# A change to a kernel

A Trainium2 kernel in raw Bass. Each change is traced through the code before it is run; then its result is given, and at the end why.

## The inputs

From the reference program:

~~~python
D_MODEL = 1024
BATCH = 1
SEQ = 256
DEPTH = 2
N_A_LAYERS = DEPTH // 2
N_B_LAYERS = DEPTH - N_A_LAYERS
HEAD_DIM = 64
A_HEADS = D_MODEL // (2 * HEAD_DIM)
A_VDIM = 2 * HEAD_DIM
A_QK_WIDTH = A_HEADS * 2 * HEAD_DIM
A_V_WIDTH = A_HEADS * A_VDIM
B_HEADS = D_MODEL // HEAD_DIM
B_WIDTH = B_HEADS * HEAD_DIM
FFN_HIDDEN = 256 * ((8 * D_MODEL // 3 + 255) // 256)
BLOCK_Q = 128
NUM_BUCKETS = 32
MAX_DISTANCE = 128
N_MOD = 9
EPS = 1e-6
DEPTH_2 = 1
N_MEM = 256
SC_WIDTH = D_MODEL
SC_KERNEL = 3
CF_WIDTH = D_MODEL
CF_KERNEL = 31
XA_HEADS = 4
XA_HEAD_DIM = D_MODEL // XA_HEADS
PEER_HEADS = 8
PEER_NKEYS = 128
PEER_TOPK = 16
PEER_QDIM = 256
PEER_HALF = PEER_QDIM // 2
PEER_EXPERTS = PEER_NKEYS * PEER_NKEYS
PEER_CHUNK = 128
IN_COLS = 3 * SC_WIDTH + 2 * CF_WIDTH + 2 * D_MODEL
_drawn_inputs = setup_inputs
def setup_inputs(seed=0):
    out = dict(first_inputs(seed))
    for name, value in second_inputs(seed + 1).items():
        if name != "x":
            out[name + "_2"] = value
    return out
def setup_inputs(seed=0):
    import zlib
    import numpy as np
    out = dict(_drawn_inputs(seed))
    spreads = {}
    factors = {'norm_g': 3.036,
     'a_lambda': 4.542,
     'a_subln_g': 3.97,
     'kv_ada_b': 3.365,
     'kv_norm_g': 4.913,
     'cf_b_pw1_2': 4.069,
     'cf_conv_b_2': 2.688,
     'cf_ln_g_2': 3.91,
     'cf_ln_b_2': 4.441,
     'cf_b_pw2_2': 3.095,
     'norm_xa_g_2': 8.0,
     'norm_mem_g_2': 7.204,
     'final_norm_g_2': 8.036,
     'norm_peer_g_2': 8.0,
     'peer_u_2': 2.673}
    for name, (base, spread) in spreads.items():
        noise = np.random.default_rng([zlib.crc32(name.encode()), seed]).standard_normal(out[name].shape)
        drawn = base * np.exp(spread * noise) if base else spread * noise
        out[name] = __import__('jax').numpy.asarray(drawn.astype(out[name].dtype))
    for name, factor in factors.items():
        out[name] = (out[name] * factor).astype(out[name].dtype)
    return out
~~~

## The kernel

This version passes the check below. Parts that the changes do not touch are left out, as marked.

~~~python
import math
from contextlib import ExitStack
import numpy as np
import concourse.bass as bass
from concourse import mybir
F32 = mybir.dt.float32
F32R = mybir.dt.float32r
U32 = mybir.dt.uint32
ACT = mybir.ActivationFunctionType
ALU = mybir.AluOpType
AX = mybir.AxisListType
P = 128
D = 1024
DC = D // P
SEQ = 256
# ... lines 16 to 18 left out
HD = 64
A_HEADS = D // (2 * HD)
B_HEADS = D // HD
# ... lines 22 to 27 left out
PH, NK, TK = 8, 128, 16
# ... lines 29 to 37 left out
ADA_TILES = 80
PAIR = 4 * P
DIRECT = 3
MOD_L0, MOD_KV, MOD_L1 = 0, 72, 88
# ... lines 42 to 46 left out
N_MEM, N_FINAL, N_MIX, N_XA, N_PEER = 7, 8, 9, 10, 11
RING = 3
OUT_BANKS = (0, 1, 2, 3, 5, 6)
BANKS = len(OUT_BANKS)
BODY = 6
TILE = DC * 2 * P
# ... lines 53 to 70 left out
LIN = {}
# ... lines 72 to 84 left out
        ln = Linear()
        ln.name, ln.tiles, ln.width = name, tiles, width
        ln.tile0, ln.chunk0, ln.unit0 = len(TILE_UNIT), len(FREE), unit
# ... lines 88 to 105 left out
        ln.unit_end, ln.freed_a, ln.freed_d = unit, counts["a"], counts["d"]
        LIN[name] = ln
# ... lines 108 to 117 left out
RAW_TILES = 2
WIDE = SEQ + 2
RSET = {n: 8 * k for k, n in enumerate([1, 2, 3, 5, 6, N_XA, N_PEER])}
SHIFTED = (1, 2, 3, 5, 6)
EIGHTH = (1, 5)
# ... lines 123 to 142 left out
def summed(q):
    return q + 1 if q < DIRECT else q
# ... lines 145 to 150 left out
        self.eng, self.sem, self.n, self.i, self.step = eng, sem, 0, None, 0
    def __call__(self, ins, lag=0):
# ... lines 153 to 157 left out
        self.i, self.step, self.start = i, step, self.n
# ... lines 159 to 164 left out
def build_program(nc, a, out):
    ctx = ExitStack()
    with ctx:
        def sb(name, shape, dt=F32):
            return ctx.enter_context(nc.sbuf_tensor(name, shape, dt))
        def sem(name):
            return ctx.enter_context(nc.semaphore(name))
        arena_at = (nc.sbuf_base + 31) // 32 * 32
        KF = 1024
        RAW_AT, WH_AT, WL_AT = 0, 6 * KF, 12 * KF
        EXT = DC * WIDE
        MOD_AT, HH_AT, HL_AT = 18 * KF, 22 * KF, 22 * KF + EXT
# ... lines 177 to 179 left out
        X_AT = VS_AT + EXT
        WORK_AT = X_AT + 2 * KF
        ARENA = WORK_AT + 14 * KF
        sb("arena", [P, ARENA])
        def place(name, at_, n, dt=F32, parts=P):
            assert at_ + n <= ARENA
            return nc.alloc_sbuf_tensor_at(name, [parts, n], dt, offset=arena_at + 4 * at_)
        def three(t, k):
            return t[:, :].rearrange("p (a b) -> p a b", a=k)
        raw = place("raw", RAW_AT, RING * TILE)
# ... lines 190 to 200 left out
        mod_ring = place("mod_ring", MOD_AT, 2 * TILE)
# ... lines 202 to 218 left out
        HHX = three(place("HHX", HH_AT, EXT, F32R), DC)
        HLX = three(place("HLX", HL_AT, EXT, F32R), DC)
        EHX = three(place("EHX", KS_AT, EXT, F32R), DC)
        ELX = three(place("ELX", VS_AT, EXT, F32R), DC)
        RAWS = {1: (HHX, HLX), 5: (HHX, HLX), 2: (EHX, ELX), 3: (EHX, ELX), 6: (EHX, ELX), N_XA: (HHX, HLX), N_PEER: (HHX, HLX)}
# ... lines 224 to 227 left out
        GUH = three(place("GUH", WORK_AT, FC * SEQ, F32R), FC)
        GUL = three(place("GUL", WORK_AT + FC * SEQ, FC * SEQ, F32R), FC)
# ... lines 230 to 236 left out
        root_one = sb("root_one", [P, SEQ + 1])
# ... lines 238 to 241 left out
        mask = sb("mask", [P, SEQ])
# ... lines 243 to 255 left out
        subk = mod_acc[:, 0, 0:2 * NK].rearrange("p (a n) -> p a n", a=2)
# ... lines 257 to 273 left out
        TX = wk(12288, 4 * WIDE, 4, WIDE)
        QT = wk(0, 2048, DC, SEQ)
        KT = wk(2048, 2048, DC, SEQ)
        V = wk(4096, 2048, TT, D)
        OT = wk(6144, 2048, DC, SEQ)
        LG = wk(8192, 1024, 2, 2, SEQ)
        EX = (wk(9216, 1024, 2, 2, SEQ), wk(12288, 1024, 2, 2, SEQ))
# ... lines 281 to 287 stand in the diff
        CV = wk(2064, DC * VP, DC, VP)
        C3 = wk(4352, 2048, DC, SEQ)
        Z = wk(6400, 2048, DC, SEQ)
        SG = wk(8448, 2048, DC, SEQ)
        CG = wk(10496, 2048, DC, SEQ)
# ... lines 293 to 308 left out
        MEM = three(place("MEM", MOD_AT + TILE, DC * SEQ), DC)
# ... lines 310 to 316 left out
        AI = mr(128, None, U32)
        BI = mr(128, None, U32)
# ... lines 319 to 330 left out
        ps = ctx.enter_context(nc.psum_tensor("ps", [P, 8, 512], F32))
# ... lines 332 to 349 left out
        def slot(ring_, g, width=None):
            lo = (g % RING) * TILE
# ... lines 352 to 364 left out
        sub_loaded = sem("sub_loaded")
# ... lines 366 to 372 left out
        decay_loaded = sem("decay_loaded")
        mem_loaded = sem("mem_loaded")
# ... lines 375 to 390 left out
        mods_ready = sem("mods_ready")
# ... lines 392 to 407 left out
        units_done = sem("units_done")
        freed = {"a": sem("freed_by_scalar"), "d": sem("freed_by_vector")}
        scores_done = sem("scores_done")
        logits_ready = sem("logits_ready")
# ... lines 412 to 432 left out
        raw_hi = sem("raw_hi")
        raw_lo = sem("raw_lo")
        raw_scaled = sem("raw_scaled")
        raw_read = sem("raw_read")
# ... lines 437 to 467 left out
        def _(sp):
            sp.dma_start(table[0:NB, :], a["rel_bias"]).then_inc(small_loaded, 16)
            sp.dma_start(onehot[:, :], a["onehot"]).then_inc(small_loaded, 16)
            sp.dma_start(lamp[:, :], a["a_lambda"].partition_broadcast(P).rearrange("q a n -> q (a n)")).then_inc(small_loaded, 16)
            sp.dma_start(fgate_b[:, :], a["fgate_b"]).then_inc(small_loaded, 16)
            sp.dma_start(prm[:, :], a["prm"]).then_inc(prm_loaded, 16)
            sp.dma_start(X[:, :, :], a["xT"]).then_inc(x_loaded, 16)
            sp.wait_ge(acc_ready, 1)
            def tiles(name, t0=0, n=None, i=None):
                ln = LIN[name]
                for t in range(t0, t0 + (ln.tiles if n is None else n)):
                    g = ln.tile0 + t
                    if g >= RING:
                        low_wait(sp, g - RING, i)
                    if name in ("x_k0", "x_k1"):
                        src = a["x_k"][t + 2 * (name == "x_k1")]
                        sp.dma_start(slot(raw, g), src).then_inc(w_loaded[g % RING], 16)
                        continue
                    src = a[name][t] if i is None else a[name][bass.ds(i * BODY + t, 1)].rearrange("a p f -> (a p) f")
                    sp.dma_start(slot(raw, g), src).then_inc(w_loaded[g % RING], 16)
            def ffn(w_in, w_out):
                tiles(w_in, 0, RING)
                with sp.Fori(0, 3) as i:
                    tiles(w_in, RING, BODY, i)
                tiles(w_in, 21, 1)
                tiles(w_out)
            ffn("f00_in", "f00_out")
            for name in ("a_q", "a_k", "a_v", "a_o"):
                tiles(name)
            ffn("f01_in", "f01_out")
            tiles("s_k")
            tiles("s_v")
            ffn("f10_in", "f10_out")
            tiles("b_q")
            tiles("b_o")
            sp.wait_ge(mods_ready, summed(ADA_TILES // 2 - 1))
            sp.dma_start(subk[:, :, :], a["subkT"]).then_inc(sub_loaded, 16)
            sp.dma_start(MEM, a["memT"]).then_inc(mem_loaded, 16)
            ffn("f11_in", "f11_out")
            for name in ("x_k0", "mix_a", "mix_g", "x_k1", "x_v", "mix_b", "sc_out", "cf_out", "mix_out", "x_q", "x_o"):
                tiles(name)
            tiles("pq", 0, 3)
            sp.wait_ge(units_done, LIN["x_o"].unit_end)
            for t in range(TT):
                sp.dma_start(HTOK[:, t, :], a["norm_peer_row"].partition_broadcast(P).rearrange("q a n -> q (a n)")
                             ).then_inc(gpeer_loaded, 16)
            tiles("pq", 3, 5)
            sp.dma_start(gfin, a["final_norm_g"].partition_broadcast(P).rearrange("q a n -> q (a n)")).then_inc(gfin_loaded, 16)
            for t in range(TT):
                for c in range(2):
                    sp.wait_ge(yo_ready, 2 * t + c + 1)
                    sp.dma_start(out[t][:, c * 512:(c + 1) * 512], XTOK[:, t, c * 512:(c + 1) * 512]).then_inc(out_written, 16)
            sp.wait_ge(out_written, 32 * TT)
        @block.gpsimd
        def _(pool):
# ... lines 523 to 531 left out
            def split(g, i=None):
                if g < N_TILES and LOW[g][0] == "p":
                    pool.wait_ge(hi_ready, at(i, BODY, g + 1))
                    nc.gpsimd.tensor_tensor(slot(w_lo, g), slot(raw, g), f32(slot(w_hi, g)), ALU.subtract
                                            ).then_inc(low["p"], 1)
# ... lines 537 to 561 left out
            def hidden(n, w_in, w_out, nxt):
                def one(j, i=None):
                    split(LIN[w_in].tile0 + j + 2, i)
                    pool.wait_ge(hidden_hi, at(i, BODY, FC * n + j + 1))
                    if i is None:
                        lo, hi = GUL[:, j, :], GUH[:, j, :]
                    else:
                        lo, hi = (g_[:, bass.ds(i * BODY + j, 1), :].rearrange("p a n -> p (a n)") for g_ in (GUL, GUH))
                    nc.gpsimd.tensor_tensor(lo, graw[:, j % 2, :], f32(hi), ALU.subtract).then_inc(hidden_lo, 1)
# ... lines 571 to 585 left out
            pool.wait_ge(units_done, LIN["f10_out"].unit_end)
            pool.wait_ge(presum_ready, PRESUM[5])
            pool.wait_ge(f_ready, 1)
            nc.gpsimd.dma_start(f_line.rearrange("a (h n) -> (a h) n", h=B_HEADS), f_neg[:, :]).then_inc(f_written, 16)
            pool.wait_ge(f_written, 16)
            nc.gpsimd.dma_start(decay.rearrange("p h n -> p (h n)"), f_line.partition_broadcast(P).rearrange("q a n -> q (a n)")
                                ).then_inc(decay_loaded, 16)
# ... lines 593 to 604 left out
            def gather(n):
# ... lines 606 to 613 left out
                if n in (6, 9, 11):
                    pool.wait_ge(units_done, CHUNK_UNIT[pq.chunk0 + 2 * {6: 5, 9: 6, 11: 7}[n] + 1])
# ... lines 616 to 627 left out
        def _(pe):
            mm, turn = nc.tensor.matmul, nc.tensor.transpose
            def freed_wait(q, i):
                if i is None:
                    e, n = FREE[q - BANKS]
                    pe.wait_ge(freed[e], n)
                    return
                e, n = FREE[q - BANKS + 2 * BODY]
                pe.wait_ge(freed[e], i * BODY + (n - BODY))
# ... lines 637 to 643 left out
            def tile_wait(g, i=None):
                low_wait(pe, g, i)
            def wparts(g):
                k = DC if TILE_WIDTH[g] == TILE else WO_K
                return [slot(r, g).rearrange("p (k n) -> p k n", k=k) for r in (w_hi, w_lo)]
            def feat_tile(name, t, i=None, mid=None, new=None, raw=False):
                ln = LIN[name]
                g = ln.tile0 + t
                tile_wait(g, i)
# ... lines 653 to 655 left out
                if new is not None and t == (RAW_TILES if raw else 0):
                    hi_sem, lo_sem, n0 = (eh_ready, el_ready, ESET[new]) if second else (hh_ready, hl_ready, SET[new])
                    for part in range(2):
                        for m in range(2):
                            q = ln.chunk0 + 2 * t + m
                            if part == 0:
                                freed_wait(q, i)
# ... lines 663 to 668 left out
                            if part == 1:
                                last.then_inc(units_done, 1)
                    return
                for m in range(2):
                    q = ln.chunk0 + 2 * t + m
                    freed_wait(q, i)
                    if m == 1 and mid is not None:
                        mid()
                    o = ps[:, OUT_BANKS[q % BANKS], 0:SEQ]
                    wk_ = lambda u, k: w[u][:, k, m * P:(m + 1) * P]
# ... lines 679 to 712 stand in the diff
                tile_wait(g)
                w = wparts(g)
                hi, lo = RAWS[n]
                wide = WIDE if n in SHIFTED else SEQ
                outs = [ps[:, OUT_BANKS[(ln.chunk0 + 2 * t + m) % BANKS], 0:wide] for m in range(2)]
                for m in range(2):
                    freed_wait(ln.chunk0 + 2 * t + m, None)
                for k in range(DC):
                    if t == 0:
                        pe.wait_ge(raw_hi, RSET[n] + k + 1)
                    for m in range(2):
                        for u in range(2):
                            mm(outs[m], w[u][:, k, m * P:(m + 1) * P], hi[:, k, 0:wide], start=(k == 0 and u == 0), stop=False)
                    if t == 0:
                        pe.wait_ge(raw_lo, RSET[n] + k + 1)
                    for m in range(2):
# ... lines 729 to 734 stand in the diff
                ln = LIN[name]
                g = ln.tile0 + t
                tile_wait(g)
                w = wparts(g)
                src = (EH, EL) if name == "x_v" else (HH, HL)
                for m in range(TT):
                    q = ln.chunk0 + TT * t + m
                    freed_wait(q, None)
                    if m == 1 and mid is not None:
                        mid()
                    product(ps[:, OUT_BANKS[q % BANKS], 0:2 * P], lambda u, k: w[u][:, k, :],
                            lambda u, k: src[u][:, k, m * P:(m + 1) * P], 0, DC, True, True, left=True
                            ).then_inc(units_done, 1)
            def mod_sum(q, i=None):
                pe.wait_ge(acc_ready, at(i, 2, summed(q)))
                if q >= 1:
                    pe.wait_ge(mods_ready, at(i, 2, summed(q) - 1))
                for m in range(4):
                    last = mm(ps_mod[:, m:m + 1], mod_acc[:, q % 2, m * P:(m + 1) * P], ones[:, 0:1],
                              start=True, stop=True)
                last.then_inc(modsum_ready, 1)
            def norm_sum(n, ks=range(DC)):
                for k in ks:
                    if n in PRESUM and 0 < k < PRE:
                        continue
                    if n in PRESUM and k == 0:
                        pe.wait_ge(presum_ready, PRESUM[n])
                    pe.wait_ge(squares_ready, 8 * RANK[n] + k + 1)
                    last = mm(ps_norm, ones[:, :], SQ[:, k, :], start=(k == 0), stop=(k == DC - 1))
                    if k == DC - 1:
                        last.then_inc(sumsq_ready, 1)
            def ffn(f, w_in, w_out, new, nxt, ada, raw_n=None):
                ln = LIN[w_in]
                more = ada is not None
                raw = raw_n is not None
# ... lines 770 to 773 left out
                pe.wait_ge(freed["a"], FREE[ln.chunk0][1] - 1)
                pe.wait_ge(freed["d"], FREE[ln.chunk0 + 1][1] - 1)
                with pe.Fori(0, 3) as i:
                    for t in range(t0, t0 + BODY):
                        q = {2: 0, 5: 1}.get(t - t0)
                        feat_tile(w_in, t, i=i, new=new, raw=raw,
                                  mid=(lambda: mod_sum(ada // 2 + q, i)) if more and q is not None else None)
# ... lines 781 to 783 left out
                lo = LIN[w_out]
                for t in range(16):
                    g = lo.tile0 + t
                    tile_wait(g)
                    m, half = t // 2, t % 2
                    q = lo.chunk0 + m
                    if half == 0:
                        freed_wait(q, None)
# ... lines 792 to 794 left out
                    product(ps[:, OUT_BANKS[q % BANKS], 0:SEQ], lambda u, k: w[u][:, k - WO_K * half, :],
                            lambda u, k: (GUH, GUL)[u][:, k, :], WO_K * half, WO_K * (half + 1), half == 0, half == 1
                            ).then_inc(units_done, 1)
# ... lines 798 to 801 left out
            def residual(name, new, nxt):
                for t in range(4):
                    feat_tile(name, t, new=new)
            def attention(kind):
# ... lines 806 to 809 left out
                def scores(s):
                    c = s - s0
                    for qt in range(TT):
# ... lines 813 to 815 left out
                        elif s:
                            pe.wait_ge(logits_ready, u - 1)
# ... lines 818 to 887 left out
            mm(ps[0:A_HEADS, OUT_BANKS[0], :], table[:, :], onehot, start=True, stop=True).then_inc(units_done, 8)
# ... lines 889 to 893 left out
            for m in range(4):
                for k in range(DC):
                    w = mod_ring[:, (k // 4) * TILE:(k // 4 + 1) * TILE].rearrange("p (k n) -> p k n", k=4)
                    last = mm(ps_direct[:, m:m + 1], w[:, k % 4, m * P:(m + 1) * P], c_act[:, k:k + 1],
                              start=(k == 0), stop=(k == DC - 1))
            last.then_inc(direct_ready, 1)
# ... lines 900 to 914 stand in the diff
            pe.wait_ge(attn_ready, STEP_END["A"])
            pe.wait_ge(sub_root, 3)
            residual("a_o", "attA", 2)
            ffn(1, "f01_in", "f01_out", "n2", 3, 36, raw_n=2)
            raw_tile("s_k", 0, 3, mid=lambda: norm_sum(3))
            raw_tile("s_k", 1, 3, mid=lambda: mod_sum(27))
            for t in range(2, 4):
                feat_tile("s_k", t, new="n3", raw=True)
# ... lines 923 to 928 left out
            tile_wait(ln.tile0 + 3)
            w = wparts(ln.tile0 + 3)
            for m in range(TT):
                freed_wait(ln.chunk0 + 6 + m, None)
            for k in range(DC):
                for m in range(TT):
                    last = product(ps[:, OUT_BANKS[(ln.chunk0 + 6 + m) % BANKS], 0:2 * P], lambda u, k: w[u][:, k, :],
                                   lambda u, k: (HH, HL)[u][:, k, m * P:(m + 1) * P], k, k + 1, k == 0, k == DC - 1, left=True)
                    if k == DC - 1:
                        last.then_inc(units_done, 1)
# ... lines 939 to 955 stand in the diff
            feat_tile("x_k0", 1, mid=lambda: norm_sum(N_MIX))
            for t in range(16):
                feat_tile("mix_a", t, new="n8")
            for t in range(8):
                feat_tile("mix_g", t)
            for t in range(2):
                feat_tile("x_k1", t)
# ... lines 963 to 990 left out
            def head_scores(h):
                e, n = FREE[LIN["pq"].chunk0 + 2 * h + 1]
                pe.wait_ge(freed[e], n)
                for t in range(TT):
# ... lines 995 to 1000 left out
                    if h == 0 and t == 0:
                        pe.wait_ge(sub_loaded, 16)
# ... lines 1003 to 1049 left out
        def _(act):
            step = Chain(act, act_step)
            f = nc.scalar.activation
            def split(g, i=None):
                if g >= N_TILES:
                    return
                act.wait_ge(w_loaded[g % RING], at(i, 16 * BODY // RING, 16 * (g // RING + 1)))
                if g >= RING:
                    act.wait_ge(units_done, at(i, 2 * BODY, TILE_UNIT[g - RING]))
                f(slot(w_hi, g), slot(raw, g), ACT.Copy).then_inc(hi_ready, 1)
            def preload(func):
                f(act_scratch[:, :], eps[:, :], func)
            def load_mod(n, i=None):
                if n >= 10:
                    act.wait_ge(mod_eaten, at(i, 4, eaten(n - 2)))
                src = a["ada"][n] if i is None else a["ada"][bass.ds(i * 4 + n, 1)].rearrange("a p f -> (a p) f")
                act.dma_start(mod_ring[:, (n % 2) * TILE:(n % 2 + 1) * TILE], src).then_inc(mod_loaded[n % 2], 16)
# ... lines 1067 to 1070 left out
            def raw_start(n):
                hi = RAWS[n][0]
# ... lines 1073 to 1085 left out
            def residual(name, nxt):
                ln = LIN[name]
                preload(ACT.Sqrt)
                for t in range(4):
                    split(ln.tile0 + t + 2)
                    if t == 0 and nxt in SHIFTED:
                        raw_start(nxt)
                    if t:
                        for k in (2 * t - 2, 2 * t - 1):
                            raw_high(nxt, k, FREE[ln.chunk0 + k][1])
                            square(nxt, k, FREE[ln.chunk0 + k][1])
                for k in (6, 7):
                    raw_high(nxt, k, FREE[ln.chunk0 + k][1])
                for k in (6, 7):
                    square(nxt, k, FREE[ln.chunk0 + k][1])
# ... lines 1101 to 1143 left out
            def ffn(n, w_in, w_out, nxt, ada, raw_n=None):
                ln = LIN[w_in]
                more = ada is not None
                raw = raw_n is not None
# ... lines 1148 to 1188 left out
                lo = LIN[w_out]
# ... lines 1190 to 1210 left out
            def exps(s):
                par = s % 2
                kind = STEPS[s][0]
                for qt in range(TT):
                    act.wait_ge(logits_ready, 2 * s + qt + 1)
                    if s >= 2:
                        act.wait_ge(probs_ready, 2 * s + qt - 3)
# ... lines 1218 to 1231 left out
            def attention(kind):
                s0, s1 = STEP0[kind], STEP_END[kind]
                def output(s):
# ... lines 1235 to 1239 left out
                    else:
                        f(OT[:, c, :], ps[:, 0, 0:SEQ], ACT.Copy).then_inc(attn_ready, 1)
# ... lines 1242 to 1272 left out
            for n in (0, 6, 1, 7, 2, 3, 4, 5):
                if n < 6:
                    act.dma_start(first_tile(n), a["ada"][n]).then_inc(first_loaded[n], 16)
                else:
                    act.dma_start(mod_ring[:, (n % 2) * TILE:(n % 2 + 1) * TILE], a["ada"][n]).then_inc(mod_loaded[n % 2], 16)
# ... lines 1278 to 1282 left out
            act.wait_ge(units_done, 8)
            f(bias_row, ps[0:A_HEADS, OUT_BANKS[0], :], ACT.Copy).then_inc(line_ready, 1)
# ... lines 1285 to 1297 left out
            ffn(0, "f00_in", "f00_out", 1, 8)
            split(LIN["a_q"].tile0 + 2)
            norm_root(1)
            shift_high("n1", 1)
            split(LIN["a_q"].tile0 + 3)
# ... lines 1303 to 1310 stand in the diff
                        raw_take(1, t, q, QT[:, q, :]).then_inc(freed["a"], 1)
                    else:
# ... lines 1313 to 1323 stand in the diff
            for c in range(3, DC):
                sub_high(c)
            residual("a_o", 2)
            split(LIN["f01_in"].tile0 + 2)
            norm_root(2)
            shift_high("n2", 2)
            ffn(1, "f01_in", "f01_out", 3, 36, raw_n=2)
# ... lines 1331 to 1334 left out
            f(fgate_hi[:, :], col("fgate_w", 0, DC * B_HEADS), ACT.Copy).then_inc(fgate_high, 1)
# ... lines 1336 to 1348 left out
            ffn(2, "f10_in", "f10_out", 5, 56)
            split(LIN["b_q"].tile0 + 2)
            norm_root(5)
            shift_high("n5", 5)
            split(LIN["b_q"].tile0 + 3)
# ... lines 1354 to 1361 stand in the diff
                        raw_take(5, t, q, QTH[:, q, :]).then_inc(qh_ready, 1)
                    else:
# ... lines 1364 to 1369 stand in the diff
            norm_root(6)
            shift_high("n6", 6)
            ffn(3, "f11_in", "f11_out", N_FINAL, None, raw_n=6)
            norm_root(N_FINAL)
# ... lines 1374 to 1380 left out
            def begin_taps(c):
                act.wait_ge(freed["d"], FREE[LIN["mix_a"].chunk0 + 4 * c + 3][1])
# ... lines 1383 to 1385 left out
            for c in range(DC):
# ... lines 1387 to 1389 left out
                if c >= 2:
                    act.wait_ge(freed["d"], FREE[LIN["mix_a"].chunk0 + 4 * (c - 2) + 3][1])
# ... lines 1392 to 1408 left out
            def short_high(k):
                act.wait_ge(freed["d"], FREE[LIN["mix_b"].chunk0 + k][1])
# ... lines 1411 to 1429 left out
            act.wait_ge(units_done, LIN["mix_b"].unit_end)
# ... lines 1431 to 1439 left out
            def merged_high(k):
                act.wait_ge(freed["d"], FREE[LIN["cf_out"].chunk0 + k][1])
# ... lines 1442 to 1514 left out
        def _(dve):
            step = Chain(dve, dve_step)
            v = nc.vector
            def split(g, i=None):
                if g < N_TILES and LOW[g][0] == "v":
                    dve.wait_ge(hi_ready, at(i, BODY, g + 1))
                    v.tensor_tensor(slot(w_lo, g), slot(raw, g), f32(slot(w_hi, g)), ALU.subtract
                                    ).then_inc(low["v"], 1)
            def mod_acc_tile(n, i=None):
                s, h = n // 2 % 2, n % 2
                if n < 6:
                    dve.wait_ge(first_loaded[n], 16)
                    w = first_tile(n)
                else:
                    dve.wait_ge(mod_loaded[h], at(i, 32, 16 * (n // 2 - 2)))
                    w = mod_ring[:, h * TILE:(h + 1) * TILE]
                w = w.rearrange("p (k n) -> p k n", k=4)
                if h:
                    step.sync()
                    dve.wait_ge(mod_eaten, at(i, 4, eaten(n - 1)))
                for j in range(4):
                    k = 4 * h + j
                    acc = mod_acc[:, 2 if k % 2 else s, :]
                    if k == 1 and n >= 2:
                        dve.wait_ge(acc_ready, at(i, 2, summed(n // 2 - 1)))
                    if k < 2:
                        ins = v.tensor_scalar(acc, w[:, j, :], c_act[:, k:k + 1], None, ALU.mult)
                    else:
                        ins = v.scalar_tensor_tensor(acc, w[:, j, :], c_act[:, k:k + 1], acc, ALU.mult, ALU.add)
                    if j < 3:
                        step(ins, lag=1)
                    else:
                        ins.then_inc(mod_eaten, 1)
                if h:
                    step.sync()
                    dve.wait_ge(mod_eaten, at(i, 4, eaten(n)))
                    v.tensor_tensor(mod_acc[:, s, :], mod_acc[:, s, :], mod_acc[:, 2, :], ALU.add
                                    ).then_inc(acc_ready, 1)
            def mod_take(q, i=None):
                dve.wait_ge(modsum_ready, at(i, 2, summed(q)))
                if i is None:
                    dst, b = mods[:, 4 * q:4 * q + 4], col("ada_b", 4 * q, 4)
                else:
                    dst = mods[:, bass.ds(i * 8 + 4 * q, 4)]
                    b = prm[:, bass.ds(i * 8 + (COL["ada_b"] + 4 * q), 4)]
                v.tensor_tensor(dst, ps_mod[:, 0:4], b, ALU.add).then_inc(mods_ready, 1)
# ... lines 1561 to 1584 left out
            def raw_begin(n, mods_done):
                g, m0 = NORMS[n]
                dve.wait_ge(mods_ready, summed((mods_done - 1) // 2))
                if n not in EIGHTH:
                    v.scalar_tensor_tensor(gain[:, :], mods[:, m0 + 8:m0 + 16], 1.0, prm[:, g:g + 8],
                                           ALU.add, ALU.mult).then_inc(raw_gain, 1)
                else:
                    step(v.scalar_tensor_tensor(gain[:, :], mods[:, m0 + 8:m0 + 16], 1.0, prm[:, g:g + 8],
                                                ALU.add, ALU.mult))
                    v.tensor_scalar(eighth[:, :], gain[:, :], 0.125, None, ALU.mult).then_inc(raw_gain, 1)
                dve.wait_ge(raw_gain, SHIFTED.index(n) + 1)
            def raw_low(n, k):
                g, m0 = NORMS[n]
                hi, lo = RAWS[n]
                dve.wait_ge(raw_hi, RSET[n] + k + 1)
# ... lines 1600 to 1603 left out
                v.scalar_tensor_tensor(lo[:, k, 0:SEQ], X[:, k, :], gk, f32(hi[:, k, 0:SEQ]), ALU.mult, ALU.subtract
                                       ).then_inc(raw_lo, 1)
            def raw_out(name, q):
                q = LIN[name].chunk0 + q
                dve.wait_ge(units_done, CHUNK_UNIT[q])
# ... lines 1609 to 1615 left out
            def take(name, q, op):
                q = LIN[name].chunk0 + q
                dve.wait_ge(units_done, CHUNK_UNIT[q])
                assert FREE[q][0] == "d"
                op(ps[:, OUT_BANKS[q % BANKS], 0:SEQ]).then_inc(freed["d"], 1)
            def ffn(n, w_in, w_out, gate0, nxt, ada, raw_n=None, begin=None):
                ln = LIN[w_in]
                more = ada is not None
                raw = raw_n is not None
                t0 = RAW_TILES if raw else 0
                def slot_(t, i=None):
# ... lines 1627 to 1634 left out
                    dve.wait_ge(units_done, at(i, 2 * BODY, CHUNK_UNIT[q]))
# ... lines 1636 to 1639 left out
                if raw:
                    split(ln.tile0 + 3)
                    raw_scale(w_in, raw_n, {2: "n2", 6: "n6"}[raw_n])
                    for t in range(RAW_TILES):
# ... lines 1644 to 1647 left out
                        v.scalar_tensor_tensor(graw[:, t % 2, :], TX[:, 2 * t + 1, 0:SEQ], TX[:, 2 * t + 1, SEQ:SEQ + 1], silu[:, t % 2, :],
                                               ALU.add, ALU.mult).then_inc(freed["d"], 1)
# ... lines 1650 to 1658 left out
                dve.wait_ge(mods_ready, summed((ada + (11 if raw else 13) if more else ADA_TILES - 1) // 2))
# ... lines 1660 to 1662 left out
                lo = LIN[w_out]
                for m in range(DC):
# ... lines 1665 to 1674 left out
                    if not more and m in (3, 4):
                        for k in range(4 * (m - 3), 4 * (m - 2)):
                            dve.wait_ge(eh_ready, ESET["n9k"] + k + 1)
                            v.tensor_tensor(EL[:, k, :], MEM[:, k, :], f32(EH[:, k, :]), ALU.subtract).then_inc(el_ready, 1)
                    if more and m in (3, 5):
                        mod_take(ada // 2 + 7 + (m - 3) // 2)
                    take(w_out, m, lambda p: v.scalar_tensor_tensor(
                        X[:, m, :], p, half_gate[:, m:m + 1], X[:, m, :], ALU.mult, ALU.add))
                    if nxt in RSET and m:
                        raw_low(nxt, m - 1)
# ... lines 1685 to 1693 stand in the diff
                    for q in (2 * t, 2 * t + 1):
                        if gate0 is None:
                            take(name, q, lambda p: v.tensor_tensor(X[:, q, :], p, X[:, q, :], ALU.add))
                        else:
                            take(name, q, lambda p: v.scalar_tensor_tensor(
# ... lines 1699 to 1713 stand in the diff
                    if s:
                        dve.wait_ge(exp_ready, u - 1)
                    if kind == "X":
                        v.reduce_max(nmax[:, par, 2 * qt:2 * qt + 2], ps_s[qt][:, :, 0:SEQ], axis=AX.X, negate=True
                                     ).then_inc(logits_ready, 1)
                        continue
                    nk = SEQ if qt == 1 else P
                    for m in range(2):
# ... lines 1722 to 1728 stand in the diff
                    last.then_inc(logits_ready, 1)
            def probs(s):
                kind, c = STEPS[s]
                par = s % 2
# ... lines 1733 to 1739 left out
                if kind == "A":
# ... lines 1741 to 1743 left out
                    for qt, nk in ((0, P), (1, SEQ)):
                        if qt:
                            dve.wait_ge(dve_step, step.n)
                        v.scalar_tensor_tensor(PR[:, qt, 0, 0:nk], EX[par][:, qt, 1, 0:nk], r[:, 2 * qt + 1:2 * qt + 2],
                                               PR[:, qt, 0, 0:nk], ALU.mult, ALU.add).then_inc(probs_ready, 1)
# ... lines 1749 to 1762 left out
            def attention(kind):
                s0, s1 = STEP0[kind], STEP_END[kind]
                logits(s0)
                for s in range(s0, s1):
                    if s + 1 < s1:
                        logits(s + 1)
                    if kind == "B" and s - s0 + 3 < DC:
                        key_low(s - s0 + 3)
                    probs(s)
                    if kind == "A" and s - s0 >= 4:
                        sub_norm(s - s0 - 4)
# ... lines 1774 to 1802 left out
            step(v.tensor_scalar(lam_vec[:, 1:2], lam_vec[:, 1:2], -LAM_INIT, None, ALU.add))
            step(v.tensor_copy(lam_vec[:, 3:4], lam_vec[:, 1:2]))
            ffn(0, "f00_in", "f00_out", MOD_L0 + 16, 1, 8, begin=lambda: raw_begin(1, 20))
            split(LIN["a_q"].tile0 + 2)
            norm(1, X, "n1", 24)
            split(LIN["a_q"].tile0 + 3)
# ... lines 1809 to 1830 stand in the diff
            for c in range(4, DC):
                sub_norm(c)
            raw_begin(2, 36)
            residual("a_o", 2, MOD_L0 + 40)
            split(LIN["f01_in"].tile0 + 2)
            norm(2, X, "n2", 36)
            ffn(1, "f01_in", "f01_out", MOD_L0 + 64, 3, 36, raw_n=2, begin=lambda: raw_begin(3, 44))
# ... lines 1838 to 1863 left out
                take("s_v", 2 * t + 1, lambda p: v.tensor_copy(VS[:, 1, t * 256:(t + 1) * 256], p))
            low4(DC - 1)
            dve.wait_ge(fz_ln, 1)
            step(v.tensor_scalar(f_z[:, :], f_z[:, :], 0.0, None, ALU.min))
# ... lines 1868 to 1883 stand in the diff
                        v.scalar_tensor_tensor(QTL[:, q, :], TX[:, q, 0:SEQ], TX[:, q, SEQ:SEQ + 1], f32(QTH[:, q, :]),
                                               ALU.add, ALU.subtract).then_inc(freed["d"], 1)
# ... lines 1886 to 1901 stand in the diff
            split(LIN["mix_a"].tile0)
            for q in range(2):
                take("x_k0", q, lambda p: v.tensor_copy(KTX[:, q, :], p))
            v.memset(U[:, :, 0:SCK - 1], 0.0)
# ... lines 1906 to 1911 left out
            def convolution():
                for c in range(DC):
# ... lines 1914 to 1929 left out
                    v.tensor_tensor(Z[:, c, :], Z[:, c, :], SQ[:, c, :], ALU.add).then_inc(conv_done, 1)
# ... lines 1931 to 2070 left out
            def choose(t, h):
                hp2 = slice(2 * h, 2 * h + 2)
                g = t * PH + h
                cs, cg = slice(h * TK, (h + 1) * TK), slice(g * TK, (g + 1) * TK)
# ... lines 2075 to 2078 left out
                hi = post(v.tensor_scalar(AI[:, cs], fp, 4, None, ALU.logical_shift_right))
                lo = post(v.tensor_scalar(BI[:, cs], fp, TK - 1, None, ALU.bitwise_and))
# ... lines 2081 to 2142 left out
            def finish(t):
                dve.wait_ge(yroot_ready, t + 1)
                step(v.reciprocal(YS[:, 2 + t:3 + t], YS[:, t:t + 1]))
                for c in range(2):
                    cs = slice(c * 512, (c + 1) * 512)
# ... lines 2148 to 2235 left out
    a["a_q"], a["a_k"], a["a_v"] = (tiles(qkv[:, n * D:(n + 1) * D]) for n in range(3))
    a["a_o"] = tiles(x["a_w_o"][0])
    a["s_k"], a["s_v"] = tiles(x["kv_w"][:, :D]), tiles(x["kv_w"][:, D:])
    a["b_q"], a["b_o"] = tiles(x["b_w_q"][0]), tiles(x["b_w_o"][0])
# ... lines 2240 to 2275 left out
~~~

## The check

Each version is built for the chip and then run in the instruction-level simulator with its race detector on. The run must end, and the outputs must be finite and agree with the reference within bounds. A version can fail by a data race, a semaphore race, a deadlock, NaN or inf, wrong values, a read of memory that it has not written, or a refusal by the build. The simulator fills memory that was never written with NaN and refuses most reads of bytes that still belong to an earlier tile.

## Change 1, to the kernel above

~~~diff
--- before.py
+++ after.py
@@ -281,7 +281,7 @@
         PR = wk(10240, 1024, 2, 2, SEQ)
         PT = (wk(11264, 1024, 2, 512), wk(13312, 1024, 2, 512))
         decay = three(place("decay", WORK_AT + 2 * KF, B_HEADS * SEQ), B_HEADS)
-        decay0 = mod_ring[:, 0:2 * P].rearrange("p (a n) -> p a n", a=2)
+        decay0 = three(place("decay0", WORK_AT + 4 * KF, B_HEADS * P), B_HEADS)
         UP = SEQ + SCK - 1
         VP = SEQ + CFK - 1
         U = wk(0, DC * UP, DC, UP)
@@ -679,34 +679,6 @@
                     xk_ = lambda u, k: src[u][:, k, :]
                     last = product(o, wk_, xk_, 0, DC, True, True)
                     last.then_inc(units_done, 1)
-            def raw_pair(name, n, mid, late):
-                ln = LIN[name]
-                for t in range(RAW_TILES):
-                    tile_wait(ln.tile0 + t)
-                w = [wparts(ln.tile0 + t) for t in range(RAW_TILES)]
-                hi, lo = RAWS[n]
-                cs = range(2 * RAW_TILES)
-                outs = [ps[:, OUT_BANKS[(ln.chunk0 + c) % BANKS], 0:WIDE] for c in cs]
-                for c in cs:
-                    freed_wait(ln.chunk0 + c, None)
-                for k in range(DC):
-                    pe.wait_ge(raw_hi, RSET[n] + k + 1)
-                    for c in cs:
-                        for u in range(2):
-                            mm(outs[c], w[c // 2][u][:, k, c % 2 * P:(c % 2 + 1) * P], hi[:, k, :],
-                               start=(k == 0 and u == 0), stop=False)
-                    pe.wait_ge(raw_lo, RSET[n] + k + 1)
-                    for c in cs:
-                        last = mm(outs[c], w[c // 2][0][:, k, c % 2 * P:(c % 2 + 1) * P], lo[:, k, :],
-                                  start=False, stop=(k == DC - 1))
-                        if k == DC - 1:
-                            last.then_inc(units_done, 1)
-                    if k < DC - 1:
-                        last.then_inc(raw_read, 1)
-                    if k == 1:
-                        mid()
-                    if k == 6:
-                        late()
             def raw_tile(name, t, n, mid=None):
                 ln = LIN[name]
                 g = ln.tile0 + t
@@ -729,6 +701,8 @@
                         last = mm(outs[m], w[0][:, k, m * P:(m + 1) * P], lo[:, k, 0:wide], start=False, stop=(k == DC - 1))
                         if k == DC - 1:
                             last.then_inc(units_done, 1)
+                    if n in EIGHTH and t == 1 and k < DC - 1:
+                        last.then_inc(raw_read, 1)
                     if k == 3 and mid is not None:
                         mid()
             def tok_tile(name, t, mid=None):
@@ -900,15 +874,14 @@
             for q in range(1, DIRECT):
                 mod_sum(q)
             ffn(0, "f00_in", "f00_out", "n0", 1, 8)
-            raw_pair("a_q", 1, mid=lambda: norm_sum(1), late=lambda: mod_sum(13))
+            raw_tile("a_q", 0, 1, mid=lambda: norm_sum(1))
+            raw_tile("a_q", 1, 1, mid=lambda: mod_sum(13))
             for t in range(2, 4):
-                feat_tile("a_q", t, new="n1", raw=True, mid=None)
-                if t == 2:
-                    mod_sum(14)
+                feat_tile("a_q", t, new="n1", raw=True)
             for t in range(4):
-                feat_tile("a_k", t, mid=(lambda: mod_sum(15 + t // 2)) if t % 2 == 0 else None)
+                feat_tile("a_k", t, mid=(lambda: mod_sum(14 + t // 2)) if t % 2 == 0 else None)
             for t in range(4):
-                tok_tile("a_v", t, mid=(lambda: mod_sum(17)) if t == 0 else None)
+                tok_tile("a_v", t, mid=(lambda: mod_sum(16 + t // 2)) if t % 2 == 0 else None)
             pe.wait_ge(freed["a"], LIN["a_v"].freed_a)
             pe.wait_ge(freed["d"], LIN["a_v"].freed_d)
             attention("A")
@@ -939,17 +912,17 @@
                 if k < DC - 1:
                     last.then_inc(kv_read, 1)
             ffn(2, "f10_in", "f10_out", "n4", 5, 56)
-            raw_pair("b_q", 5, mid=lambda: norm_sum(5), late=lambda: mod_sum(37))
+            raw_tile("b_q", 0, 5, mid=lambda: norm_sum(5))
+            raw_tile("b_q", 1, 5, mid=lambda: mod_sum(37))
             for t in range(2, 4):
-                feat_tile("b_q", t, new="n5", raw=True, mid=None)
-                if t == 2:
-                    mod_sum(38)
-            mod_sum(39)
+                feat_tile("b_q", t, new="n5", raw=True)
             pe.wait_ge(freed["d"], LIN["b_q"].freed_d)
-            pe.wait_ge(mods_ready, summed(ADA_TILES // 2 - 1))
+            pe.wait_ge(mods_ready, summed(37))
             attention("B")
             pe.wait_ge(attn_ready, STEP_END["B"])
+            mod_sum(38)
             residual("b_o", "attB", 6)
+            mod_sum(39)
             ffn(3, "f11_in", "f11_out", "n6", N_FINAL, None, raw_n=6)
             pe.wait_ge(el_ready, ESET["n9k"] + DC)
             feat_tile("x_k0", 0, mid=lambda: norm_sum(N_FINAL))
@@ -1303,8 +1276,8 @@
             for t in range(4):
                 if t > 1:
                     split(LIN["a_q"].tile0 + t + 2)
-                if t:
-                    load_mod(28 + t + 1)
+                if t == 3:
+                    load_mod(30)
                 for m in range(2):
                     q = 2 * t + m
                     if t < RAW_TILES:
@@ -1313,11 +1286,11 @@
                         take("a_q", q, QT[:, q, :], scale=HD ** -0.5)
             for t in range(4):
                 split(LIN["a_k"].tile0 + t + 2)
-                load_mod(32 + t + 1)
+                load_mod(31 + t)
             for t in range(4):
                 split(LIN["a_v"].tile0 + t + 2)
-                if t == 0:
-                    load_mod(37)
+                if t < 3:
+                    load_mod(35 + t)
                 take("a_v", 2 * t, V[:, 0, t * 256:(t + 1) * 256])
             attention("A")
             sub_sqrt(3)
@@ -1354,8 +1327,8 @@
             for t in range(4):
                 if t > 1:
                     split(LIN["b_q"].tile0 + t + 2)
-                if t in (1, 2):
-                    load_mod(76 + t + 1)
+                if t == 3:
+                    load_mod(78)
                 for q in (2 * t, 2 * t + 1):
                     qq = LIN["b_q"].chunk0 + q
                     if t < RAW_TILES:
@@ -1364,6 +1337,7 @@
                         act.wait_ge(units_done, CHUNK_UNIT[qq])
                         f(QTH[:, q, :], ps[:, OUT_BANKS[qq % BANKS], 0:SEQ], ACT.Copy, scale=HD ** -0.5).then_inc(qh_ready, 1)
                     f(KH[:, q, :], KS[:, q, :], ACT.Copy).then_inc(kh_ready, 1)
+            load_mod(79)
             attention("B")
             residual("b_o", 6)
             split(LIN["f11_in"].tile0 + 2)
@@ -1685,9 +1659,13 @@
                 if nxt in RSET:
                     raw_low(nxt, DC - 1)
                 split(lo.tile0 + 2 * DC + 1)
-            def residual(name, nxt, gate0=None):
+            def residual(name, nxt, gate0=None, late_mods=False):
                 for t in range(4):
                     split(LIN[name].tile0 + t + 2)
+                    if late_mods and t == 0:
+                        mod_take(38)
+                    if late_mods and t < 2:
+                        mod_acc_tile(78 + t)
                     if t > 1:
                         raw_low(nxt, 2 * t - 4)
                         raw_low(nxt, 2 * t - 3)
@@ -1699,15 +1677,16 @@
                                 X[:, q, :], p, mods[:, gate0 + q:gate0 + q + 1], X[:, q, :], ALU.mult, ALU.add))
                 for k in range(4, DC):
                     raw_low(nxt, k)
+            def causal_keys():
+                dve.wait_ge(decay_loaded, 16)
+                for h in range(0, B_HEADS, 8):
+                    causal = mask[:, P:SEQ].unsqueeze(1).broadcast_to([P, 8, P])
+                    keys = decay[:, h:h + 8, :]
+                    v.tensor_tensor(decay0[:, h:h + 8, :], keys[:, :, 0:P], causal, ALU.add)
+                    step(v.tensor_tensor(keys[:, :, P:SEQ], keys[:, :, P:SEQ], causal, ALU.add))
             def logits(s):
                 kind, c = STEPS[s]
                 par = s % 2
-                if kind == "B":
-                    causal = mask[:, P:SEQ].unsqueeze(1).broadcast_to([P, 2, P])
-                    keys = decay[:, 2 * c:2 * c + 2, :]
-                    dve.wait_ge(logits_ready, 2 * s)
-                    step(v.tensor_tensor(decay0, keys[:, :, 0:P], causal, ALU.add), lag=1)
-                    step(v.tensor_tensor(keys[:, :, P:SEQ], keys[:, :, P:SEQ], causal, ALU.add))
                 for qt in range(TT):
                     u = 2 * s + qt
                     dve.wait_ge(scores_done, u + 1)
@@ -1722,7 +1701,7 @@
                         if kind == "A":
                             b = bias[:, c, SEQ - nk:SEQ]
                         else:
-                            b = decay[:, 2 * c + m, :] if qt else decay0[:, m, :]
+                            b = decay[:, 2 * c + m, :] if qt else decay0[:, 2 * c + m, :]
                         last = v.tensor_tensor_reduce(out=LG[:, qt, m, 0:nk], in0=ps_s[qt][:, m, 0:nk], in1=b,
                                                       scale=-1.0, scalar=3.0e38, op0=ALU.add, op1=ALU.min,
                                                       accum_out=nmax[:, par, 2 * qt + m:2 * qt + m + 1])
@@ -1809,22 +1788,22 @@
             mod_take(13)
             raw_scale("a_q", 1, "n1")
             for t in range(4):
-                mod_acc_tile(28 + t)
                 if t > 1:
                     split(LIN["a_q"].tile0 + t + 2)
-                if t == 2:
-                    mod_take(14)
+                    mod_acc_tile(26 + t)
             for t in range(4):
-                mod_acc_tile(32 + t)
                 split(LIN["a_k"].tile0 + t + 2)
                 if t % 2 == 0:
-                    mod_take(15 + t // 2)
+                    mod_take(14 + t // 2)
+                mod_acc_tile(30 + t)
                 for q in (2 * t, 2 * t + 1):
                     take("a_k", q, lambda p: v.tensor_copy(KT[:, q, :], p))
             for t in range(4):
                 split(LIN["a_v"].tile0 + t + 2)
-                if t == 0:
-                    mod_take(17)
+                if t % 2 == 0:
+                    mod_take(16 + t // 2)
+                if t < 2:
+                    mod_acc_tile(34 + t)
                 take("a_v", 2 * t + 1, lambda p: v.tensor_copy(V[:, 1, t * 256:(t + 1) * 256], p))
             dve.wait_ge(bias_loaded, 16)
             attention("A")
@@ -1868,16 +1847,16 @@
             step(v.tensor_tensor(f_z[:, :], f_t[:, :], f_z[:, :], ALU.subtract))
             step(v.memset(f_t[:, :], 1.0))
             v.tensor_tensor_scan(f_neg[:, :], f_t[:, :], f_z[:, :], 0.0, ALU.mult, ALU.add).then_inc(f_ready, 1)
-            ffn(2, "f10_in", "f10_out", MOD_L1 + 16, 5, 56, begin=lambda: raw_begin(5, 64))
+            ffn(2, "f10_in", "f10_out", MOD_L1 + 16, 5, 56, begin=lambda: (causal_keys(), raw_begin(5, 64)))
             split(LIN["b_q"].tile0 + 2)
             norm(5, X, "n5", 68)
             split(LIN["b_q"].tile0 + 3)
             mod_take(37)
             raw_scale("b_q", 5, "n5")
             for t in range(4):
-                mod_acc_tile(76 + t)
                 if t > 1:
                     split(LIN["b_q"].tile0 + t + 2)
+                    mod_acc_tile(74 + t)
                 for q in (2 * t, 2 * t + 1):
                     dve.wait_ge(qh_ready, q + 1)
                     if t < RAW_TILES:
@@ -1886,16 +1865,13 @@
                         continue
                     take("b_q", q, lambda p: v.scalar_tensor_tensor(QTL[:, q, :], p, HD ** -0.5, f32(QTH[:, q, :]),
                                                                     ALU.mult, ALU.subtract))
-                if t == 2:
-                    mod_take(38)
             for c in range(3):
                 key_low(c)
+            attention("B")
+            raw_begin(6, 76)
+            residual("b_o", 6, MOD_L1 + 40, late_mods=True)
+            split(LIN["f11_in"].tile0 + 2)
             mod_take(39)
-            dve.wait_ge(decay_loaded, 16)
-            attention("B")
-            raw_begin(6, 80)
-            residual("b_o", 6, MOD_L1 + 40)
-            split(LIN["f11_in"].tile0 + 2)
             norm(6, X, "n6", 80)
             ffn(3, "f11_in", "f11_out", MOD_L1 + 64, N_FINAL, None, raw_n=6)
             norm(N_FINAL, X, dst=X)
~~~

### Trace

1. Inventory, in diff order.
 - `decay0`: was 256 words of `mod_ring`, is now [P, 16, 128] at `WORK_AT + 4 * KF`.
 - PE: `raw_pair` removed. `raw_tile` gains the `raw_read` increment for `n in EIGHTH and t == 1`.
 - PE, layer A: `mod_sum` 14 to 17 move into a_k and a_v.
 - PE, layer B: `mod_sum(38)` moves after attention B and `mod_sum(39)` after `residual("b_o", ...)`. The `mods_ready` wait drops from `summed(39)` to `summed(37)`.
 - ACT: `load_mod` 30 to 37 and 78, 79 are rescheduled.
 - DVE: `residual` gains `late_mods`. `causal_keys` replaces the per-step masking in `logits` and is called from the `begin` of the f10 ffn. `mod_acc_tile` and `mod_take` calls move, `raw_begin(6, 80)` becomes `raw_begin(6, 76)`, and `mod_take(39)` follows `split(LIN["f11_in"].tile0 + 2)`.

2. `decay0` bytes. KF is 1024 words, as `X_AT + 2 * KF` gives X its 8*256 = 2048 words. `decay` covers WORK words 2048 to 2048+16*256 = 6144. `decay0` covers 4096 to 4096+16*128 = 6144. Does this overlap live data? Yes: `decay0[:, 0:8]` is 4096..5120, which is `decay` heads 8..11. The first trip of `causal_keys` (h=0) overwrites those heads before the second trip (h=8) reads them. `decay0[:, 8]` is then built from word 4096, which holds head 0. The qt=1 keys of head 8 come from masked copies of heads 0 and 1. This is a fault if the program gets that far.

3. PE raw tiles. `raw_tile("a_q", 0, 1)` waits `raw_hi`/`raw_lo` for each k, then tile 1 reads the same HHX/HLX. `raw_read` gets 7 increments (k=0..6) in tile 1, the same number as `raw_pair` gave, and tile 1 reads each k after tile 0 has finished it. The width is 258 words per output, under 512 in a bank. `norm_sum(1)` at k=3 of tile 0 writes `ps_norm`, as for s_k. `wide` is WIDE for 1 and 5, both in SHIFTED. This closes as far as printed.

4. Modulation tiles in layer A. DVE accumulates 28, 29 (a_q t=2, 3), then 30..33 (a_k), then 34, 35 (a_v t=0, 1). PE sums 14 at a_k t=0, 15 at t=2 (tiles 30, 31 done at t=0, 1), 16 at a_v t=0 and 17 at t=2. Each matches a `mod_take` at the same t. ACT loads 30, then 31..34, then 35..37. Load n waits for tile n-2 to be eaten: load 30 needs tile 28, eaten at DVE a_q t=2. ACT issues all loads up to 37 before attention, as before. This closes.

5. Gains for norm 6. `raw_begin(6, 76)` waits `summed(37)`, so columns 0..151 exist. By the stride of the other calls (raw_begin(1, 20) covers 40 columns), 76 covers 152 columns. The residual gate at MOD_L1+40 is columns 128..135. The wait is sufficient.

6. Where does `causal_keys` run? It waits `decay_loaded` 16. Pool issues that DMA only after `pool.wait_ge(units_done, LIN["f10_out"].unit_end)`. The call to `begin` in DVE's `ffn` is in left-out lines, so its position has to be bounded. `raw_begin(5, ...)` creates the gain for norm 5, and `raw_low(nxt, m - 1)` first runs at m=1, directly after `take(w_out, m, ...)`. A gain made after that would be too late, so `begin` is called no later than just before the take of m=1.

7. PE against that bound. f10_out has 8 chunks over `BANKS` = 6. For chunk 7 `freed_wait` needs `FREE` of chunk 1, which DVE frees by the m=1 take (`assert FREE[q][0] == "d"`). DVE sits in `causal_keys`, so chunk 7 never starts. `unit_end` is not reached, Pool does not load `decay`, and DVE never leaves. This cycle rests on the inferred place of `begin`, so a second, independent place is worth tracing.

8. Late modulation in layer B. SP order is `tiles("b_o")`, then `sp.wait_ge(mods_ready, summed(ADA_TILES // 2 - 1))`, which is summed(39) = 39, then subk, mem and `ffn("f11_in", ...)`. So no f11_in tile is loaded before `mod_take(39)` increments `mods_ready`. Before the change that take came ahead of attention B. Now it comes after `residual("b_o", 6, ..., late_mods=True)` and one more split.

9. ACT in `residual("b_o", 6)`. t=0 and t=1 split b_o tiles 2 and 3, and t=1 also does `raw_high` k=0, 1. At t=2 the first line is `split(ln.tile0 + 4)`. b_o has 4 tiles and ACT continues afterwards with `split(LIN["f11_in"].tile0 + 2)`, so this is f11_in tile 0. It does `act.wait_ge(w_loaded[g % RING], ...)` for a load SP has not issued. `raw_high` for k=2, 3 comes after it, so ACT stops there.

10. DVE in the same residual. t=0: `mod_take(38)` is met by PE's `mod_sum(38)` and then tile 78. t=1: tile 79. t=2: `raw_low(6, 0)` and `raw_low(6, 1)` have their `raw_hi`, unless the split of f11_in tile 0 already blocks. t=3: `raw_low(6, 2)` waits `raw_hi >= RSET[6] + 3`, which ACT has not given. Could the take come earlier by another route? No: `mod_take(39)` is printed only after the residual. PE's `mod_sum(39)` may run, but it does not increment `mods_ready`. The cycle is SP on `mods_ready` 39, DVE on `hi_ready` at the split of f11_in tile 0, ACT on `w_loaded`, and SP again. No timing avoids it.

11. Remaining places. `causal_keys` leaves its first operation without `step`, and the following `step` is later on the same engine; the Trainium skill's VectorE page says program order alone does not make a same-engine read-after-write safe, while the body of Chain is left out. Moving `decay0` off `mod_ring` does release the ring for late loads 78 and 79. Neither touches the cycles.

12. Weighing. The cycle of steps 8 to 10 is certain from printed lines. The one of steps 6 and 7 would be met earlier, in f10, and is of the same kind. The overlap of step 2 matters only in a run that gets past the `decay_loaded` wait. The forecast is a deadlock, with the program never ending.

Verdict before the run: it deadlocks (chance of passing: 2 in 100).

### Result

The version deadlocked.

~~~text
DeadlockException: Deadlock detected!
simulate(): machine quiescent with 11 timeline(s) still parked — deadlock:
  Core 0: DVE waits for PL, PL waits for ACT, ACT waits for DVE.
  The program has branches, so an instruction said to be still to come may never run.
  Core 0: DVE is stuck at I-18130 (TensorTensor, kernel.py:1685): decay_loaded (Sem120) is 0 and must be >= 16. PL I-1122 (DMACopy, kernel.py:591) would add 16, but comes 11 instructions after I-1104, where PL is stuck.
  Core 0: PL is stuck at I-1104 (TensorTensor, kernel.py:554): squares_ready (Sem144) is 32 and must be >= 34. ACT I-14478 (Activation, kernel.py:1043) would add 1, but comes 9 instructions after I-14463, where ACT is stuck; 55 more instructions would add to it.
  Core 0: ACT is stuck at I-14463 (Activation, kernel.py:1048): raw_gain (Sem180) is 3 and must be >= 4. DVE I-18139 (TensorScalarPtr, kernel.py:1568) would add 1, but comes 6 instructions after I-18130, where DVE is stuck; 1 more instruction would add to it.
  Core 0: 
~~~

## Trying a fix

Steps 6 and 7 found `causal_keys` waiting too early. DVE's `decay_loaded` 0 of 16 precedes gain 5: ACT's `raw_gain` 3 of 4, then Pool's `squares_ready` 32 of 34, a tighter cycle than step 7's. The wait belongs before attention B; steps 2 and 8 to 10 need mending too.

~~~diff
--- before.py
+++ after.py
@@ -282,5 +282,5 @@
         PT = (wk(11264, 1024, 2, 512), wk(13312, 1024, 2, 512))
         decay = three(place("decay", WORK_AT + 2 * KF, B_HEADS * SEQ), B_HEADS)
-        decay0 = three(place("decay0", WORK_AT + 4 * KF, B_HEADS * P), B_HEADS)
+        decay0 = LG[:, 0, :, 0:P]
         UP = SEQ + SCK - 1
         VP = SEQ + CFK - 1
@@ -486,6 +486,8 @@
                     src = a[name][t] if i is None else a[name][bass.ds(i * BODY + t, 1)].rearrange("a p f -> (a p) f")
                     sp.dma_start(slot(raw, g), src).then_inc(w_loaded[g % RING], 16)
-            def ffn(w_in, w_out):
+            def ffn(w_in, w_out, mid=None):
                 tiles(w_in, 0, RING)
+                if mid is not None:
+                    mid()
                 with sp.Fori(0, 3) as i:
                     tiles(w_in, RING, BODY, i)
@@ -501,8 +503,9 @@
             tiles("b_q")
             tiles("b_o")
-            sp.wait_ge(mods_ready, summed(ADA_TILES // 2 - 1))
-            sp.dma_start(subk[:, :, :], a["subkT"]).then_inc(sub_loaded, 16)
-            sp.dma_start(MEM, a["memT"]).then_inc(mem_loaded, 16)
-            ffn("f11_in", "f11_out")
+            def late_loads():
+                sp.wait_ge(mods_ready, summed(ADA_TILES // 2 - 1))
+                sp.dma_start(subk[:, :, :], a["subkT"]).then_inc(sub_loaded, 16)
+                sp.dma_start(MEM, a["memT"]).then_inc(mem_loaded, 16)
+            ffn("f11_in", "f11_out", mid=late_loads)
             for name in ("x_k0", "mix_a", "mix_g", "x_k1", "x_v", "mix_b", "sc_out", "cf_out", "mix_out", "x_q", "x_o"):
                 tiles(name)
@@ -1683,5 +1686,4 @@
                     causal = mask[:, P:SEQ].unsqueeze(1).broadcast_to([P, 8, P])
                     keys = decay[:, h:h + 8, :]
-                    v.tensor_tensor(decay0[:, h:h + 8, :], keys[:, :, 0:P], causal, ALU.add)
                     step(v.tensor_tensor(keys[:, :, P:SEQ], keys[:, :, P:SEQ], causal, ALU.add))
             def logits(s):
@@ -1693,4 +1695,7 @@
                     if s:
                         dve.wait_ge(exp_ready, u - 1)
+                    if kind == "B" and qt == 0:
+                        causal = mask[:, P:SEQ].unsqueeze(1).broadcast_to([P, 2, P])
+                        step(v.tensor_tensor(decay0, decay[:, 2 * c:2 * c + 2, 0:P], causal, ALU.add))
                     if kind == "X":
                         v.reduce_max(nmax[:, par, 2 * qt:2 * qt + 2], ps_s[qt][:, :, 0:SEQ], axis=AX.X, negate=True
@@ -1702,5 +1707,5 @@
                             b = bias[:, c, SEQ - nk:SEQ]
                         else:
-                            b = decay[:, 2 * c + m, :] if qt else decay0[:, 2 * c + m, :]
+                            b = decay[:, 2 * c + m, :] if qt else decay0[:, m, :]
                         last = v.tensor_tensor_reduce(out=LG[:, qt, m, 0:nk], in0=ps_s[qt][:, m, 0:nk], in1=b,
                                                       scale=-1.0, scalar=3.0e38, op0=ALU.add, op1=ALU.min,
@@ -1848,5 +1853,5 @@
             step(v.memset(f_t[:, :], 1.0))
             v.tensor_tensor_scan(f_neg[:, :], f_t[:, :], f_z[:, :], 0.0, ALU.mult, ALU.add).then_inc(f_ready, 1)
-            ffn(2, "f10_in", "f10_out", MOD_L1 + 16, 5, 56, begin=lambda: (causal_keys(), raw_begin(5, 64)))
+            ffn(2, "f10_in", "f10_out", MOD_L1 + 16, 5, 56, begin=lambda: raw_begin(5, 64))
             split(LIN["b_q"].tile0 + 2)
             norm(5, X, "n5", 68)
@@ -1868,4 +1873,5 @@
             for c in range(3):
                 key_low(c)
+            causal_keys()
             attention("B")
             raw_begin(6, 76)
~~~

Before attention B, Pool can load `decay` without DVE. SP now loads f11_in tiles 0 to 2 before waiting for `mods_ready` 39, enough for DVE to reach `mod_take(39)`. `decay0` takes the LG words that the reduction then overwrites in place, after `exp_ready` frees them; no space is added. The risk is left-out lines: a name sharing `mod_ring` with tiles 78 and 79 during attention B would race. That stays possible, but a pass is likelier. Chance of passing: 72 in 100.

The patched version passed the check.

The pass confirms the whole patch; no hunk was tested alone, and the patched version was not run on a chip. It cures the fault, and gives up the up-front masking of all heads for qt=0, now done per pair in `logits`. The try's "Pool can load `decay` without DVE" holds only for DVE work after the wait: Pool first needs `f_ready`, which DVE gives earlier in its stream. The pass showed no `mod_ring` race.

## Why change 1 failed

The deciding rule comes from the code: an engine runs its stream in order, so a wait must not precede, on its own engine, work that its producer needs. Before the change the wait stood after the `key_low` loop, behind all of that work.

A chip would hang too (not run): these are real semaphore waits, and the Trainium skill's page on debugging hangs names unsatisfiable waits as a cause.

The trace in hindsight. The forecast of a deadlock was right. Step 6 found the wait that stops DVE. It inferred the place of `begin`, whose call is in left-out lines, from printed lines; of that place the message confirms only that DVE stops before the gain. Step 7 closed the cycle through PE, whereas the message closes it through ACT, with Pool stopped before its `units_done` wait.

The cycle of steps 8 to 10 is real but was never reached. The patched version lacks it, because `late_loads` runs after the first `RING` = 3 f11_in tiles. The overlap of step 2 is also real, words 4096 to 6144, and no run showed it; placing `decay0` in LG, words 8192 to 9216, removes it.

To carry over. When a wait moves earlier on an engine, follow everything that its producer must get past first, through every engine that this waits on in turn, and check that nothing there needs an increment which the waiting engine issues only after the wait.
